# Modulated transformer layer with gated convolution, window attention and gated feed-forward

A Trainium2 kernel in Tile, and a series of changes to it. Each change is traced through the code, then its result is given.

The kernel runs one layer over 576 tokens in two halves, holding activations as 128-partition tiles with tokens along the free dimension. The projections are built from `F32R` high and low parts by three matmuls per block, as in `mm3`, and the feed-forward up-projection uses seven block products per pair, taken in `S_ORDER`, except that the first `N_PRE` pairs take products 1 and 2 early. Most weight chunks arrive by DMA in four `wraw` slots, and `split_unit` turns them, unless `hold` names other tiles, into `whi` and `wlo` tiles a few units ahead of the matmuls. PSUM is divided among the one-bank tags `m0`, `m1`, `s2`, `s3` and the two-bank tags `cva` and `sa`, each with a single slot. The scheduler orders engines by tile dependences and slot releases, except in the `tc.manual_schedule` stretches, where the order of the code is kept on the named engines.

## The inputs

The reference program's inputs, by name, type and shape:

~~~text
x_prompt: float32 [1, 512, 1024]
x_sample: float32 [1, 64, 1024]
cache_k: float32 [1, 1, 128, 4, 64]
cache_v: float32 [1, 1, 128, 4, 64]
cache_conv: float32 [1, 1, 30, 1024]
c_prompt: float32 [1, 1024]
c_sample: float32 [1, 1024]
rel_table: float32 [32, 16]
w_ada: float32 [1, 1024, 6144]
b_ada: float32 [1, 6144]
norm1_g: float32 [1, 1024]
norm2_g: float32 [1, 1024]
w_in: float32 [1, 1024, 5632]
sink: float32 [1, 16]
w_attn_out: float32 [1, 1024, 1024]
dw_w: float32 [1, 31, 1024]
dw_b: float32 [1, 1024]
conv_ln_g: float32 [1, 1024]
conv_ln_b: float32 [1, 1024]
w_conv_out: float32 [1, 1024, 1024]
w_out: float32 [1, 1024, 1024]
w_ffn_up: float32 [1, 1024, 5632]
w_ffn_down: float32 [1, 2816, 1024]
final_g: float32 [1024]
~~~

## The kernel

This version passes the check below. Parts that the changes do not touch are left out, as marked.

~~~python
import math
from contextlib import ExitStack
import numpy as np
import concourse.bass as bass
import concourse.tile as tile
from concourse import mybir
from concourse._compat import with_exitstack
from concourse.masks import make_identity
F32 = mybir.dt.float32
BF16 = mybir.dt.bfloat16
F32R = mybir.dt.float32r
AF = mybir.ActivationFunctionType
ALU = mybir.AluOpType
PSUM = bass.MemoryType.PSUM
DRAM = bass.MemoryType.DRAM
P = 128
D = 1024
KT = D // P
NS = 64
NP = 512
NT = NS + NP
CA = 320
CB = NT - CA
HALF = ((0, CA), (CA, NT))
SEG = (((0, NS, 1), (NS, CA, 0)), ((CA, NT, 0),))
HB = NT // 2
HALF2 = ((0, HB), (HB, NT))
SEG2 = (((0, NS, 1), (NS, HB, 0)), ((HB, NT, 0),))
NCH = NT // 64
DFF = 2816
FT = DFF // P
CW = 31
HIST = CW - 1
ZW = HIST + NS + HIST + NP
YW = NT + HIST
EPS = 1e-6
WINDOW = 128
BAND = WINDOW + 64
NB_KEYS = WINDOW + NT
NBLK = NB_KEYS // 64
V_N1, V_N2, V_NF, V_LG, V_LB, V_DB, V_BA, V_DW, V_SK, V_CT = 0, 8, 16, 24, 32, 40, 48, 96, 344, 352
V_W = 368
SH1, SC1, GT1, SH2, SC2, GT2 = 0, 8, 16, 24, 32, 40
N_EARLY = 4
SIDE = 5
LOADS = (0, -1, 1, 2, 3, -2, 4, 5, 6, 7)
ROW_SH = (0, 6)
ROW_AT = 4
COL_SH = tuple(k for k in range(KT) if k not in ROW_SH)
ENG = mybir.EngineType
TAPS = (2, 1, 1)
EARLY, LESS = 8, 2
FCH = ((0, 8), (8, 16), (16, 22))
N_PRE = 8
S_ORDER = (1, 6, 2, 5, 7, 3, 4)
LO_V = ((6, 7), (6, 5, 7, 3))
H2_FROM = 3
ROWS, ROWS_AT = 6, 3
N_GLU = [("g", i) if s == 0 else ("a", i) for i in range(8) for s in range(2)]
N_P0 = [("v", 0), ("k", 0)] + [("q", i) for i in range(4)]
N_P1 = [("v", 1), ("k", 1)] + [("q", 4 + i) for i in range(4)]
N_GA = [("ga", i) for i in range(8)]
N_GB = [("gb", i) for i in range(8)]
N_IN = N_GLU + N_P0 + N_P1 + N_GB[:N_EARLY] + N_GA + N_GB[N_EARLY:]
@with_exitstack
def layer_kernel(ctx: ExitStack, tc: tile.TileContext, a):
    nc = tc.nc
    cp = ctx.enter_context(tc.tile_pool(name="cp", bufs=1))
    ps = ctx.enter_context(tc.tile_pool(name="ps", bufs=1, space=PSUM))
    dr = ctx.enter_context(tc.tile_pool(name="dr", bufs=1, space=DRAM))
    def sb(shape, tag, dt=F32, bufs=1):
        return cp.tile(shape, dt, tag=tag, name=tag, bufs=bufs)
    def bank(tag):
        return ps.tile([P, 512], F32, tag=tag, name=tag)
    def bank2(tag):
        return ps.tile([P, 2, 512], F32, tag=tag, name=tag)
    vec = sb([P, V_W], "vec")
    nc.sync.dma_start(out=vec, in_=a["vec"])
    one = sb([P, P], "one")
    nc.vector.memset(one, 1.0)
    crow = []
    for g in range(2):
        t = sb([P, D], f"kv{2 + g}")
        (nc.vector if g else nc.gpsimd).memset(t, 0.0)
        nc.sync.dma_start(out=t[0:1], in_=a["crow"][:, D * g : D * g + D])
        crow.append(t)
    ident = sb([P, P], "ident")
    make_identity(nc, ident)
# ... lines 89 to 93 left out
    nc.vector.memset(zc, 0.0)
    zr = sb([P, 1], "zr", F32R)
    nc.vector.tensor_copy(out=zr, in_=zc)
    epsc = sb([P, 1], "epsc")
    nc.vector.memset(epsc, EPS)
    def rstd_rows(out, sqs, n, mk, whole=True):
        c = {CA: 80, CB: 128, HB: 96}[n]
        m = n // c
        st = out[:c, 504 : 504 + m]
        rs = sb([P, 4], "rs", bufs=2)[:c, :m]
        dgs = []
        def zero():
            nc.tensor.matmul(st, lhsT=one1[:, :c], rhs=zc[0:1].to_broadcast([1, m]), start=True, stop=False)
        def add(sq, last):
            for j in range(m):
                nc.tensor.matmul(
                    st[:, j : j + 1], lhsT=sq[:, j * c : j * c + c], rhs=ones[:, 0:1], start=False, stop=last and j == m - 1
                )
        def root():
            nc.scalar.activation(out=rs, in_=st, func=AF.Sqrt, bias=epsc[:c])
            nc.vector.reciprocal(out=rs, in_=rs)
            dg = mk()[:c, :n].rearrange("p (j x) -> p j x", x=c)
            dgs.append(dg)
            for j in range(m):
                if j % 2:
                    nc.scalar.activation(out=dg[:, j], in_=ident[:c, :c], func=AF.Copy, scale=rs[:, j : j + 1])
                else:
                    nc.vector.tensor_scalar(out=dg[:, j], in0=ident[:c, :c], scalar1=rs[:, j : j + 1], scalar2=None, op0=ALU.mult)
        def spread():
            for j in range(m):
                nc.tensor.matmul(out[:, j * c : j * c + c], lhsT=one[:c], rhs=dgs[0][:, j], start=True, stop=True)
            return out[:, :n]
        zero()
        if not whole:
            return add, root, spread
        for i, sq in enumerate(sqs):
            add(sq, i == len(sqs) - 1)
        root()
        return spread()
    def to_psum(cbs, g, tag):
        t = bank2(tag).rearrange("p a b -> p (a b)")
        nc.scalar.copy(out=t, in_=cbs[g])
        cbs[g] = t
    def shift_split(x, o, hi, lo, f, h):
        for s0, s1, g in SEG[h]:
            xs = x[:, s0 - o : s1 - o]
            nc.scalar.activation(out=hi[:, s0:s1], in_=xs, func=AF.Identity, bias=ada[:, f, g : g + 1])
            nc.vector.scalar_tensor_tensor(
                out=lo[:, s0:s1], in0=xs, scalar=ada[:, f, g : g + 1], in1=hi[:, s0:s1].bitcast(F32),
                op0=ALU.add, op1=ALU.subtract,
            )
    def vcol(o, i):
        return vec[:, o + i : o + i + 1]
# ... lines 147 to 155 left out
    for i, (key, _, nk) in enumerate(chunks):
        for k0 in range(0, nk, 4):
            units.append((i, key, k0, min(4, nk - k0), None))
    def add_chunk(key, src, nk, split=True):
        chunks.append((key, src, nk))
        if split:
            for k0 in range(0, nk, 4):
                units.append((len(chunks) - 1, key, k0, min(4, nk - k0), None))
    oldest = {}
    def add_pair(i):
        for x, kind in enumerate("gu"):
            add_chunk(("f" + kind, i), a["w_up"][2 * i + x], KT, False)
        c = len(chunks) - 1
        for m in S_ORDER:
            if i < N_PRE and m < 3:
                continue
            oldest[len(units)] = c if m == 4 else c - 1
            units.append((c, ("st", i, m), 0, 4, (c, m)))
    pre0 = len(chunks)
    for i in range(N_PRE):
        add_chunk(("pre", i), a["w_up"][2 * i], KT, False)
    first_two = [x for i in range(N_PRE + 1) for x in ((i, 1), (i - 1, 2)) if 0 <= x[0] < N_PRE]
    for i, m in first_two:
        oldest[len(units)] = pre0 + max(0, i - (m == 1))
        units.append((pre0 + i, ("st", i, m), 0, 4, (pre0 + i + 1, m)))
    for c, (f0, f1) in enumerate(FCH):
        for i in range(f0, f1):
            add_pair(i)
        for h in range(2 if c == len(FCH) - 1 else 1):
            for n in range(8):
                add_chunk(("fd", n, c, h), a["w_dn"][n][:, f0:f1], f1 - f0)
    units[: 2 * SIDE] = units[0 : 2 * SIDE : 2] + units[1 : 2 * SIDE : 2]
    last_unit = {u[1]: j for j, u in enumerate(units)}
    raws, split = {}, {}
    state = {"raw": 0, "unit": 0}
    RAW, SPL = 4, 4
    hold = {}
    def load_raw():
        i = state["raw"]
        key, src, nk = chunks[i]
        t = sb([P, KT, P], "wraw", bufs=RAW)
        nc.sync.dma_start(out=t[:, :nk], in_=src)
        raws[i] = t
        state["raw"] = i + 1
    sums = {}
    def pair_source(c, m):
        if m in (1, 2):
            return raws[c - 1][:, 4 * m - 4 : 4 * m]
        if m == 4:
            return raws[c][:, 4:8]
        g0, g1, u0, u1 = (raws[c - 1 + x // 2][:, 4 * (x % 2) : 4 * (x % 2) + 4] for x in range(4))
        def total(op, x, y):
            t = pair_sum()
            op(out=t, in0=x, in1=y)
            return t
        if m == 6:
            sums[c, 5] = total(nc.vector.tensor_add, u0, u1)
            sums[c, 6] = total(nc.vector.tensor_sub, sums[c, 5], g0)
        elif m == 7:
            sums[c, 7] = total(nc.vector.tensor_sub, g0, u0)
        elif m == 3:
            sums[c, 3] = total(nc.vector.tensor_sub, g1, sums[c, 6])
        return sums[c, m]
    n_sum = [0]
    def pair_sum():
        n_sum[0] += 1
        return ft([P, 4, P], f"wx{n_sum[0] % 4}")
    def split_unit():
        i, key, k0, n, pair = units[state["unit"]]
        while state["raw"] <= i:
            load_raw()
        src = pair_source(*pair) if pair else raws[i][:, k0 : k0 + n]
        where = hold.get((key, k0))
        if where is None:
            hi = sb([P, 4, P], "whi", F32R, bufs=SPL)[:, :n]
            lo = sb([P, 4, P], "wlo", F32R, bufs=SPL)[:, :n]
        else:
            hi, lo = where()
        nc.scalar.copy(out=hi, in_=src)
        last = key[0] == "fd" and key[2] == len(FCH) - 1
        eng = nc.vector if last or (pair and pair[1] in LO_V[key[1] >= FCH[0][1]]) else nc.gpsimd
        eng.tensor_sub(out=lo, in0=src, in1=hi.bitcast(F32))
        split[key, k0] = (hi, lo)
        state["unit"] += 1
    def weights(key, ahead=2):
        while state["unit"] <= min(len(units) - 1, last_unit[key] + ahead):
            split_unit()
        most = units[last_unit[key]][0] + 1 + RAW
        if state["unit"] < len(units):
            most = min(most, oldest.get(state["unit"], units[state["unit"]][0]) + RAW)
        while state["raw"] < min(len(chunks), most):
            load_raw()
        def w(k, whole=False):
            hi, lo = split[key, k // 4 * 4]
            return hi.rearrange("p k n -> p (k n)") if whole else (hi[:, k % 4], lo[:, k % 4])
        return w
    def mm3(out, w, k, xh, xl, first, last, again=False):
        hi, lo = w(k)
        nc.tensor.matmul(out, lhsT=hi, rhs=xh, start=first, stop=False, skip_group_check=again)
        nc.tensor.matmul(out, lhsT=hi, rhs=xl, start=False, stop=False, skip_group_check=again)
        nc.tensor.matmul(out, lhsT=lo, rhs=xh, start=False, stop=last, skip_group_check=again)
    mmtags = {"l": ["m0", "m1"], "i": 0}
    def mmbank():
        l = mmtags["l"]
        mmtags["i"] += 1
        return bank(l[mmtags["i"] % len(l)])
    def gemm(key, xs, halves=(0, 1)):
        out = []
        for h in halves:
            w = weights(key, 1 + h)
            b = mmbank()
            n = HALF[h][1] - HALF[h][0]
            for k in range(KT):
                xh, xl = xs(k, h)
                mm3(b[:, :n], w, k, xh, xl, k == 0, k == KT - 1)
            out.append(b[:, :n])
        return out
    with tc.tile_pool(name="sp", bufs=1) as sp:
        def st(shape, tag, dt=F32, bufs=1):
            return sp.tile(shape, dt, tag=tag, name=tag, bufs=bufs)
        wat = {}
        def load_wat(k):
            if k % 4 < 2:
                q = sb([P, 2, D], f"qa{2 + k % 4}")
                t = [q[:, 0], q[:, 1].rearrange("p (i n) -> p i n", n=P)]
            else:
# ... lines 282 to 289 left out
        def load_first(k0):
            for i in range(SIDE):
                nc.sync.dma_start(out=raws[i][:, k0 : k0 + 4], in_=a["w_in"][i][:, k0 : k0 + 4])
        def in_pair(tags):
            return tuple(sb([P, 4, P], t, F32R) for t in tags)
        def in_kv(j):
            t = sb([P, 2, 4, P], f"kv{j}", F32R)
            return t[:, 0], t[:, 1]
# ... lines 298 to 316 left out
        FULL = ((0, NS, 1), (NS, NT, 0))
        cdram = dr.tile([2, D], F32, tag="cdram", name="cdram")
# ... lines 319 to 327 left out
        rstd = sb([P, NT], "gbr2")
        def ada_cols(out, wt, cbt, dumps, gs=(0, 1)):
            for g in gs:
                nc.vector.scalar_tensor_tensor(
                    out=dumps[g], in0=wt, scalar=1.0, in1=cbt[g], op0=ALU.mult, op1=ALU.mult,
                    accum_out=out[:, g : g + 1],
                )
        def scales(which, src, bias, norm, k0, k1):
            for k in range(k0, k1):
                nc.vector.scalar_tensor_tensor(
                    out=sc_a[:, which, k], in0=src[:, k], scalar=bias[:, k : k + 1],
                    in1=vcol(norm, k).to_broadcast([P, 2]), op0=ALU.add, op1=ALU.mult,
                )
        def ada_col(k):
            if k in ROW_SH:
                return
            for i in range(KT):
                nc.tensor.matmul(
                    cols[:, 2 * k : 2 * k + 2], lhsT=wat[k][1][:, i], rhs=ct[:, i], start=i == 0, stop=i == KT - 1
                )
        def make_t(k):
            for s0, s1, g in FULL:
                nc.vector.scalar_tensor_tensor(
                    out=xt[k][:, s0:s1], in0=xt[k][:, s0:s1], scalar=sc_a[:, 0, k, g : g + 1],
                    in1=rstd[:, s0:s1], op0=ALU.mult, op1=ALU.mult,
                )
        def shift(k):
            f = SH1 + k
            src = cols[:, 2 * k : 2 * k + 2]
            if k in ROW_SH:
                src = ada[:, f]
                if k == 0:
                    ada_cols(src, wat[k][1], cbs, dumps)
            if k == 0:
                nc.vector.tensor_scalar_add(out=ada[:, f], in0=src, scalar1=vcol(V_BA, f))
            else:
                nc.scalar.activation(out=ada[:, f], in_=src, func=AF.Identity, bias=vcol(V_BA, f))
        def scale(k):
            if k == 0:
                nc.vector.tensor_scalar(
                    out=sc_a[:, 0, k], in0=sc1[:, k], scalar1=vcol(V_N1, k), scalar2=bsn[:, k : k + 1],
                    op0=ALU.mult, op1=ALU.add,
                )
                return
            nc.scalar.activation(
                out=sc_a[:, 0, k], in_=sc1[:, k], func=AF.Identity, scale=vcol(V_N1, k), bias=bsn[:, k : k + 1]
            )
        def row(k, g):
            if k < KT:
                ada_cols(sc1[:, k], wat[k][0], cbs, dumps, (g,))
        def make_h(k):
            f = SH1 + k
            make_t(k)
            for s0, s1, g in FULL:
                nc.scalar.activation(
                    out=hh[k][:, s0:s1], in_=xt[k][:, s0:s1], func=AF.Identity, bias=ada[:, f, g : g + 1]
                )
            row(k + 1, 0)
            row(k + 1, 1)
            for s0, s1, g in FULL:
                nc.vector.scalar_tensor_tensor(
                    out=hl[k][:, s0:s1], in0=xt[k][:, s0:s1], scalar=ada[:, f, g : g + 1],
                    in1=hh[k][:, s0:s1].bitcast(F32), op0=ALU.add, op1=ALU.subtract,
                )
            if k == ROW_AT:
                for n in ROW_SH[1:]:
                    ada_cols(ada[:, SH1 + n], wat[n][1], cbs, dumps)
        def kpass(k, i):
            first, last = k == 0 and i == 0, k == KT - 1 and i == 2
            for h, (c0, c1) in enumerate(HALF):
                for t in range(SIDE):
                    if accs[t][h] is None:
                        continue
                    w = split[chunks[t][0], k // 4 * 4][1 if i == 1 else 0][:, k % 4]
                    x = hl[k] if i == 2 else hh[k]
                    nc.tensor.matmul(
                        accs[t][h], lhsT=w, rhs=x[:, c0:c1], start=first and h == 0, stop=last and (h == 0 or t % 2 == 1)
                    )
        with tc.manual_schedule(engines={ENG.PE, ENG.DVE, ENG.Activation, ENG.Pool}):
            nc.scalar.activation(out=ct, in_=vec[:, V_CT : V_CT + 16].rearrange("p (k g) -> p k g", g=2), func=AF.Silu)
            nc.vector.scalar_tensor_tensor(
                out=bsn, in0=vec[:, V_BA + SC1 : V_BA + SC1 + 8], scalar=1.0, in1=vec[:, V_N1 : V_N1 + 8],
                op0=ALU.add, op1=ALU.mult,
            )
            def broadcast(g):
                t = bank2("cva" if g else "sa")
                for j in range(2):
                    nc.tensor.matmul(
                        t[:, j], lhsT=one, rhs=crow[g][:, 512 * j : 512 * j + 512], start=True, stop=True
                    )
                nc.scalar.activation(out=cb[:, g], in_=t.rearrange("p a b -> p (a b)"), func=AF.Silu)
            for k in range(KT):
                sq = sb([P, NT], f"z{4 + k % 4}")
                if k == 1:
                    nc.gpsimd.tensor_mul(out=sq, in0=xt[k], in1=xt[k])
                else:
                    nc.scalar.activation(out=sq, in_=xt[k], func=AF.Square)
                if k in (5, 7):
                    broadcast(k // 7)
                if k == 1:
                    nc.vector.tensor_add(out=ssum, in0=sq0, in1=sq)
                elif k > 1:
                    nc.vector.tensor_add(out=ssum, in0=ssum, in1=sq)
                sq0 = sq
            warm = st([P, 1], "warm")
            nc.scalar.activation(out=warm, in_=epsc, func=AF.Sqrt)
            tails = bank2("sa")
            for j in range(2):
                nc.tensor.matmul(tails[:, j], lhsT=zr.to_broadcast([P, P]), rhs=zr.to_broadcast([P, 512]), start=True, stop=False)
            cols = bank("s3")
            idle = bank("s2")
            outs = [bank("m0"), bank("m1")]
            def keep_up(n):
                for _ in range(n):
                    nc.tensor.matmul(idle, lhsT=zr.to_broadcast([P, P]), rhs=zr.to_broadcast([P, 512]), start=True, stop=True)
            keep_up(6)
            parts_ = [rstd_rows(outs[h], None, c1 - c0, lambda h=h: sb([P, CA], f"gbr{1 - h}" if h else "lsum"), False) for h, (c0, c1) in enumerate(HALF)]
            for h, (c0, c1) in enumerate(HALF):
                parts_[h][0](ssum[:, c0:c1], True)
            ada_cols(sc1[:, 0], wat[0][0], cbs, dumps)
            scale(0)
            keep_up(4)
            split_unit()
            for h in range(2):
                parts_[h][1]()
            for h, (c0, c1) in enumerate(HALF):
                nc.scalar.copy(out=rstd[:, c0:c1], in_=parts_[h][2]())
                split_unit()
                if h == 0:
                    keep_up(4)
            for _ in range(SIDE - 3):
                split_unit()
            ada_col(0)
            shift(0)
            make_h(0)
            keep_up(8)
            ada_col(1)
            cva = bank2("cva")
            acc_a = [bank("m0"), bank("m1"), bank("s2"), cva[:, 0], cva[:, 1]]
            acc_b = [tails[:, j // 2, CB * (j % 2) : CB * (j % 2) + CB] for j in range(4)]
            accs = [[acc_a[t][:, :CA], acc_b[t] if t < len(acc_b) else None] for t in range(SIDE)]
            for k in range(KT):
                n = k + 1
                if n < KT:
                    scale(n)
                    shift(n)
                    make_h(n)
                for i in range(3):
                    if i == 2 and k + 2 < KT:
                        ada_col(k + 2)
                    kpass(k, i)
                for _ in range({1: 3, 2: 2}.get(k, 0)):
                    split_unit()
        nc.sync.dma_start(out=cdram.rearrange("g d -> (g d)").unsqueeze(0), in_=cb[0:1].rearrange("p g d -> p (g d)"))
    def hx(k, h):
        c0, c1 = HALF[h]
        return hh[k][:, c0:c1], hl[k][:, c0:c1]
    zt = [sb([P, ZW], f"z{i}") for i in range(8)]
    cc = sb([P, 8, HIST], "gbr1")
    nc.sync.dma_start(out=cc, in_=a["ccT"])
    for i in range(8):
        nc.gpsimd.tensor_copy(out=zt[i][:, 0:HIST], in_=cc[:, i])
        nc.gpsimd.memset(zt[i][:, HIST + NS : 2 * HIST + NS], 0.0)
    ncv = sb([P, 8, 2, HIST], "ncv")
    mid = ctx.enter_context(ExitStack())
    ap_ = mid.enter_context(tc.tile_pool(name="ap", bufs=1))
    def at(shape, tag, dt=F32, bufs=1):
        return ap_.tile(shape, dt, tag=tag, name=tag, bufs=bufs)
    Z_P = 2 * HIST + NS
    sgs = {}
    def evac_g(h, b):
        c0, c1 = HALF[h]
        if h == 0:
            sgs[0] = at([P, NT], "sv")
        nc.scalar.activation(out=sgs[0][:, c0:c1], in_=b, func=AF.Sigmoid)
    def evac_a(i, h, b):
        z, s = zt[i], sgs[0]
# ... lines 505 to 514 left out
    cvtags = {"l": ["cva", "sa"]}
    def run_bg(n, first=None):
        for x in range(n):
            while pending and len(active) < len(cvtags["l"]):
# ... lines 519 to 534 left out
    def conv_done(i, acc):
        nc.scalar.copy(out=zt[i][:, 0:NS], in_=acc[:, 0:NS])
        nc.scalar.copy(out=zt[i][:, NS:NT], in_=acc[:, NS + HIST : YW])
        done.append(i)
        if len(done) == 2:
            ln["sum"] = sb([P, NT], "lsum")
            nc.gpsimd.tensor_add(out=ln["sum"], in0=zt[done[0]][:, :NT], in1=zt[i][:, :NT])
        elif len(done) > 2:
            nc.gpsimd.tensor_add(out=ln["sum"], in0=ln["sum"], in1=zt[i][:, :NT])
# ... lines 544 to 557 left out
    def run_pbg(n):
        for _ in range(min(n, len(pbg))):
            pbg.pop(0)()
# ... lines 561 to 580 left out
    rbd = dr.tile([16, 64 * 255], F32, tag="rbd", name="rbd")
# ... lines 582 to 594 left out
    def proj(kind, i, halves=(0, 1)):
        for h in halves:
            products(kind, i, h)()
# ... lines 598 to 626 left out
    def gbs(i):
        return 4 + (i // 2 + 2) % 4
# ... lines 629 to 668 left out
    def put_k(p, src, c0):
        n = src.shape[-1]
        for s in range(2):
            r = slice(64 * s, 64 * s + 64)
            dst = kh[p][r, s, c0 : c0 + n]
            nc.scalar.copy(out=dst, in_=src[r])
            nc.vector.tensor_sub(out=kl[p][r, s, c0 : c0 + n], in0=src[r], in1=dst.bitcast(F32))
    def put_v(p, src, b0, n, compact=False):
        for s in range(2):
            r = slice(64 * s, 64 * s + 64)
            x = src[r] if compact else src[r, :, 64 * s : 64 * s + 64]
            dst = vh[p][r, b0 : b0 + n, 64 * s : 64 * s + 64]
            nc.scalar.copy(out=dst, in_=x)
            nc.vector.tensor_sub(out=vl[p][r, b0 : b0 + n, 64 * s : 64 * s + 64], in0=x, in1=dst.bitcast(F32))
    def evac_kv_out(t, p, h, b):
        if h == 0:
            nc.scalar.copy(out=t[:, p, 0:64], in_=b[:, 0:64])
        else:
            nc.scalar.copy(out=t[:, p, 64:192], in_=b[:, CB - 128 : CB])
    def evac_k(p, h, b):
        put_k(p, b, WINDOW + HALF[h][0])
        evac_kv_out(ko, p, h, b)
    vds = {}
    def evac_v(p, h, b):
# ... lines 693 to 701 left out
        for c in range(c0, c1, 4):
            late.append(lambda wait=False, c=c, n=min(4, c1 - c): turn_v(p, vd, c, n, wait))
    late = []
    def turn_v(p, vd, c, n, wait):
        t = bank("s3")
        for x in range(n):
            nc.tensor.transpose(t[:, x * P : (x + 1) * P], vd[:, c + x].rearrange("p a b -> p (a b)"), ident)
        put = lambda: put_v(p, t[:, : n * P].rearrange("p (c x) -> p c x", x=P), 2 + c, n)
        return put if wait else put()
    def evac_q(j, h, b):
        p, i = j // 4, j % 4
        c0, c1 = HALF[h]
        src = b.rearrange("p (c t) -> p c t", t=64)
        dh = qh[p][:, c0 // 64 : c1 // 64, i]
        nc.scalar.activation(out=dh, in_=src, func=AF.Copy, scale=-0.125)
        nc.vector.scalar_tensor_tensor(
            out=ql[p][:, c0 // 64 : c1 // 64, i], in0=src, scalar=-0.125, in1=dh.bitcast(F32),
            op0=ALU.mult, op1=ALU.subtract,
        )
    def chunk_range(ch):
        b0 = 0 if ch == 0 else max(3, ch)
        j0 = 0 if ch <= 0 else max(0, 3 - ch)
        return b0, j0
# ... lines 725 to 763 left out
    def transposes(p, ch, u):
        _, j0 = chunk_range(ch)
        if u == 0:
            pts[0] = bank2("sa").rearrange("p a b -> p (a b)")[:, : 3 * 256].rearrange("p (j u x) -> p j u x", u=2, x=P)
        for j in range(j0, 3):
            nc.tensor.transpose(pts[0][:, j, u], probs[u][:, j].rearrange("p a b -> p (a b)"), ident)
    def parts(ch):
        _, j0 = chunk_range(ch)
        pt = pts[0]
        ph = at([P, 3, 2, P], "ph", F32R)
        pl = at([P, 3, 2, P], "pl", F32R)
        nc.scalar.copy(out=ph[:, j0:3], in_=pt[:, j0:3])
        nc.vector.tensor_sub(out=pl[:, j0:3], in0=pt[:, j0:3], in1=ph[:, j0:3].bitcast(F32))
        return ph, pl
# ... lines 778 to 853 left out
    with tc.tile_pool(name="lp", bufs=1) as lp:
        def lt(shape, tag, dt=F32, bufs=1):
            return lp.tile(shape, dt, tag=tag, name=tag, bufs=bufs)
# ... lines 857 to 862 left out
        for j, f in enumerate([GT1 + k for k in range(8)] + [SH2 + k for k in range(8)] + [SC2 + k for k in range(8)]):
            ada_todo.append((KT + len(ROW_SH) + j, f))
        def ada_bg(wait=None):
            j, f = ada_todo.pop(0)
            t = lt([P, D], "wat2", bufs=2)
            if wait is not None:
                nc.vector.tensor_copy(out=t[:, 0:1], in_=wait[:, 0:1])
            nc.sync.dma_start(out=t, in_=a["w_ada_n"][j])
            ada_cols(ada[:, f], t, cbs, [dump2, dump2])
            nc.vector.tensor_scalar_add(out=ada[:, f], in0=ada[:, f], scalar1=vcol(V_BA, f))
        mmtags["l"] = ["m0", "m1", "s2", "s3"]
        def ln_mean():
            mu = bank2("sa")
            for h, (c0, c1) in enumerate(HALF):
                nc.tensor.matmul(mu[:, h, : c1 - c0], lhsT=ones, rhs=ln["sum"][:, c0:c1], start=True, stop=True)
            ln["mu"] = mu
# ... lines 879 to 890 left out
        def ln_rstd():
            var = bank2("cva")
            ln["r"] = [
                rstd_rows(var[:, h], [t[:, c0:c1] for t in ln["sq"]], c1 - c0, lambda: lt([P, NT], "ltmp", bufs=2))
                for h, (c0, c1) in enumerate(HALF)
            ]
# ... lines 897 to 908 left out
        def att(k, h):
            p, i = k // 4, k % 4
            c0, c1 = HALF[h]
            return qh[p][:, c0 // 64 : c1 // 64, i], ql[p][:, c0 // 64 : c1 // 64, i]
# ... lines 913 to 932 left out
        def cx(k, h):
            c0, c1 = HALF[h]
            return ch_[k][:, c0:c1], cl_[k][:, c0:c1]
# ... lines 936 to 938 left out
        def in_kv(j, part):
            if part == 0:
                kvw[j] = [sb([P, 2, 4, P], f"kv{2 * j + x}", F32R) for x in range(2)]
            return kvw[j][0][:, part], kvw[j][1][:, part]
# ... lines 943 to 961 left out
    fp = ctx.enter_context(tc.tile_pool(name="fp", bufs=1))
    def ft(shape, tag, dt=F32, bufs=1):
        if tag.startswith("gbr"):
            return sb(shape, tag, dt)
        return fp.tile(shape, dt, tag=tag, name=tag, bufs=bufs)
    def tt():
        return ft([P, HB], "t", bufs=12)
    xtags = ["wx0", "wx1", "wx2", "wx3", "gbr0", "gbr1", "gbr2", "f21"]
    for j in range(2):
        for part in range(2):
            tg = xtags[4 * j + 2 * part : 4 * j + 2 * part + 2]
            hold[("wo", 6 + j), 4 * part] = lambda tg=tg: tuple(ft([P, 4, P], t, F32R) for t in tg)
    x1 = []
    for k in range(8):
        t = sb([P, NT], f"z{k}")
        nc.sync.dma_start(out=t, in_=a["xT"][:, k])
        x1.append(t)
    def mx(k, h):
        c0, c1 = HALF2[h]
        return mh[k][:, c0:c1], ml[k][:, c0:c1]
    def residual(n, h, b, kind, ssq=None):
        c0, c1 = HALF2[h]
        for s0, s1, g in SEG2[h]:
            nc.vector.scalar_tensor_tensor(
                out=x1[n][:, s0:s1], in0=b[:, s0 - c0 : s1 - c0], scalar=ada[:, kind + n, g : g + 1],
                in1=x1[n][:, s0:s1], op0=ALU.mult, op1=ALU.add,
            )
        if ssq is None:
            return
        q = sb([P, CA], ("ko", "vo")[h])[:, :HB] if n == 0 else tt()
        nc.scalar.activation(out=q, in_=x1[n][:, c0:c1], func=AF.Square)
        if n % 7 == 0:
            ssq.append(q)
        else:
            nc.gpsimd.tensor_add(out=ssq[0], in0=ssq[0], in1=q)
    def half_rstd(h, ssq, tag):
        return rstd_rows(bank(tag), ssq, HB, lambda: sb([P, CA], "lsum"))
    def product(out, w, xs, n, first=True):
        for k in range(n):
            mm3(out, w, k, *xs(k), first and k == 0, k == n - 1, not first)
    half = lambda t: (t[:, :HB], t[:, HB:])
    parts_of = {}
    for j in range(4):
        for m, i in ((1, j), (2, 4 + j), (6, 8 + j), (5, 12 + j)):
            parts_of[m, j] = half(sb([P, NT], f"h{i}", F32R))
    for x, m in enumerate((7, 3, 4)):
        for j in range(4):
            if j % 2 == 0:
                kvt = sb([P, 4, HB], f"kv{2 * x + j // 2}", F32R)
            parts_of[m, j] = (kvt[:, 2 * (j % 2)], kvt[:, 2 * (j % 2) + 1])
    n_part = [0]
    def make_parts(m, j, src):
        hi, lo = parts_of[m, j]
        nc.scalar.copy(out=hi, in_=src)
        (nc.gpsimd if m in (7, 4) else nc.vector).tensor_sub(out=lo, in0=src, in1=hi.bitcast(F32))
    def make_h2(k, h, r, x):
        c0, c1 = HALF2[h]
        for s0, s1, g in SEG2[h]:
            nc.vector.scalar_tensor_tensor(
                out=x[:, s0 - c0 : s1 - c0], in0=x1[k][:, s0:s1], scalar=sc_a[:, 1, k, g : g + 1],
                in1=r[:, s0 - c0 : s1 - c0], op0=ALU.mult, op1=ALU.mult,
            )
        for s0, s1, g in SEG2[h]:
            xs = x[:, s0 - c0 : s1 - c0]
            nc.scalar.activation(out=xs, in_=xs, func=AF.Identity, bias=ada[:, SH2 + k, g : g + 1])
    def wo(n, h):
        w = weights(("wo", n), 1 + h)
        b = mmbank()[:, :HB]
        product(b, w, lambda k: mx(k, h), KT)
        return b
    mmtags["l"] = ["m0", "m1", "s2", "s3"]
    r2, ssqs = [None, None], [[], []]
    b0 = ft([P, 8, HB], "b0")
    for n in range(8):
        residual(n, 0, wo(n, 0), GT1, ssqs[0])
    for n in range(8):
        residual(n, 1, wo(n, 1), GT1, ssqs[1])
        if n == H2_FROM - 1:
            r2[0] = half_rstd(0, ssqs[0], "cva")
        if n >= H2_FROM:
            k = n - H2_FROM
            make_h2(k, 0, r2[0], b0[:, k])
            make_parts(1 + k // 4, k % 4, b0[:, k])
    r2[1] = half_rstd(1, ssqs[1], "sa")
    for k in range(8 - H2_FROM, 8):
        make_h2(k, 0, r2[0], b0[:, k])
        make_parts(1 + k // 4, k % 4, b0[:, k])
    def st_product(out, i, m, first, ahead=2):
        product(out, weights(("st", i, m), ahead), lambda j: parts_of[m, j], 4, first)
    early = {}
    ones_ = [sb([P, 4, HB], f"kv{6 + x}") for x in range(2)]
    for i, m in first_two:
        if m == 1:
            early[i] = [bank(("m0", "m1", "s2", "s3")[i % 4])[:, :HB], ones_[i // 4][:, i % 4]]
        bk, t = early[i]
        st_product(bk, i, m, m == 1)
        if m == 1:
            nc.scalar.copy(out=t, in_=bk)
        else:
            early[i] = t, tt()
            nc.scalar.activation(out=early[i][1], in_=bk, func=AF.Silu)
    b1 = [sb([P, 8, HB], f"qa{x}") for x in (1, 3)]
    h01, h11 = (lambda j: b1[0][:, j]), (lambda j: b1[1][:, j])
    t1, t2 = (lambda j: b1[0][:, 4 + j]), (lambda j: b1[1][:, 4 + j])
    for j in range(4):
        make_h2(j, 1, r2[1], h01(j))
        make_h2(4 + j, 1, r2[1], h11(j))
        nc.vector.tensor_sub(out=t1(j), in0=h01(j), in1=b0[:, j])
        nc.vector.tensor_sub(out=t2(j), in0=h11(j), in1=t1(j))
        make_parts(6, j, t2(j))
    for j in range(4):
        make_parts(5, j, t1(j))
    for j in range(4):
        nc.vector.tensor_sub(out=h01(j), in0=h11(j), in1=h01(j))
        make_parts(7, j, h01(j))
    for j in range(4):
        make_parts(3, j, h11(j))
    for j in range(4):
        nc.vector.tensor_sub(out=t2(j), in0=b0[:, 4 + j], in1=t2(j))
        make_parts(4, j, t2(j))
    cb3 = {}
    def gate_start():
        for g in range(2):
            cb3[g] = sb([P, KT, P], "wraw", bufs=RAW).rearrange("p k n -> p (k n)")
            nc.sync.dma_start(out=cb3[g], in_=cdram[g].partition_broadcast(P))
            to_psum(cb3, g, ("cva", "sa")[g])
    dump3 = sb([P, D], "lsum", BF16)
    def gate_row(k):
        t = sb([P, KT, P], "wraw", bufs=RAW).rearrange("p k n -> p (k n)")
        nc.sync.dma_start(out=t, in_=a["w_ada_n"][KT + len(ROW_SH) + 24 + k])
        ada_cols(ada[:, GT2 + k], t, cb3, [dump3, dump3])
        nc.vector.tensor_scalar_add(out=ada[:, GT2 + k], in0=ada[:, GT2 + k], scalar1=vcol(V_BA, GT2 + k))
    acts = {}
    def up(i):
        c1, c6, c5, c7 = (bank(t)[:, :HB] for t in ("m0", "m1", "s2", "s3"))
        def six():
            st_product(c6, i, 6, True)
        if i < N_PRE:
            u, sil = early[i]
            six()
        else:
            u, sil = tt(), tt()
            st_product(c1, i, 1, True)
            nc.scalar.copy(out=u, in_=c1)
            six()
            st_product(c1, i, 2, False)
            nc.scalar.activation(out=sil, in_=c1, func=AF.Silu)
        x = i % 8
        if x % 4 == 0:
            fq[:] = [sb([P, 4, NT], f"qa{x // 4 + 2 * y}", F32R) for y in range(2)]
        acts[i] = hi, lo = fq[0][:, x % 4], fq[1][:, x % 4]
        def act(t, bk, s):
            s0, s1 = HALF2[t]
            nc.vector.tensor_mul(out=bk, in0=bk, in1=s)
            nc.scalar.copy(out=hi[:, s0:s1], in_=bk)
            nc.vector.tensor_sub(out=lo[:, s0:s1], in0=bk, in1=hi[:, s0:s1].bitcast(F32))
        nc.vector.tensor_add(out=u, in0=c6, in1=u)
        st_product(c5, i, 5, True)
        v = tt()
        nc.vector.tensor_add(out=v, in0=c5, in1=u)
        st_product(c7, i, 7, True)
        nc.vector.tensor_add(out=v, in0=c7, in1=v)
        st_product(c5, i, 3, False)
        nc.vector.tensor_add(out=c5, in0=c5, in1=u)
        nc.scalar.activation(out=c5, in_=c5, func=AF.Silu)
        st_product(c7, i, 4, False)
        act(1, c5, v)
        nc.vector.tensor_add(out=c7, in0=c7, in1=u)
        act(0, c7, sil)
    fq = [None, None]
    n_dn = [0]
    def down(out, n, c, h, k0=0, k1=None, wh=0):
        f0, f1 = FCH[c]
        k1 = f1 - f0 if k1 is None else k1
        w = weights(("fd", n, c, wh), 2)
        s0, s1 = HALF2[h]
        for k in range(k0, k1):
            hi, lo = acts[f0 + k]
            mm3(out, w, k, hi[:, s0:s1], lo[:, s0:s1], k == 0, k == f1 - f0 - 1)
    for c in range(len(FCH) - 1):
        for i in range(*FCH[c]):
            up(i)
        mmtags["i"] = 3
        if c == 0:
            yt = [ft([P, 8, HB], "b0"), *(sb([P, 4, HB], f"kv{6 + x}") for x in range(2))]
            ysum = [[yt[0][:, n] for n in range(8)], [yt[1 + n // 4][:, n % 4] for n in range(8)]]
            gate_start()
        for n in range(8):
            for h in range(2):
                b = mmbank()[:, :HB]
                down(b, n, c, h)
                if c == 0:
                    nc.scalar.copy(out=ysum[h][n], in_=b)
                else:
                    nc.vector.tensor_add(out=ysum[h][n], in0=b, in1=ysum[h][n])
                    residual(n, h, ysum[h][n], GT2)
            if c == 0:
                gate_row(n)
    c = len(FCH) - 1
    for i in range(*FCH[c]):
        up(i)
    mmtags["i"] = 3
    ssqs = [[], []]
    for n in range(8):
        b = mmbank()[:, :HB]
        down(b, n, c, 0)
        residual(n, 0, b, GT2, ssqs[0])
    rst = [rstd_rows(bank(("cva", "sa")[h]), None, HB, lambda: tt(), False) for h in range(2)]
    def stats(h, i):
        rst[h][0](ssqs[h][i], i == 1)
    for n in range(7):
        b = mmbank()[:, :HB]
        down(b, n, c, 1, wh=1)
        residual(n, 1, b, GT2, ssqs[1])
        if n == 0:
            stats(0, 0)
            stats(0, 1)
            rst[0][1]()
        if n == 1:
            r = rst[0][2]()
            for k in range(8):
                nc.vector.scalar_tensor_tensor(
                    out=x1[k][:, :HB], in0=x1[k][:, :HB], scalar=vcol(V_NF, k), in1=r, op0=ALU.mult, op1=ALU.mult,
                )
                nc.sync.dma_start(out=a["o_y"][:, k, :HB], in_=x1[k][:, :HB])
    b = mmbank()[:, :HB]
    weights(("fd", 7, c, 1))
    with tc.manual_schedule(engines={ENG.PE, ENG.DVE, ENG.Activation, ENG.Pool}):
        nc.scalar.activation(out=sb([P, 4], "rs", bufs=2)[:, 0:1], in_=ssqs[1][0][:, 0:1], func=AF.Sqrt)
        for k in range(5, 7):
            nc.scalar.activation(out=x1[k][:, HB:], in_=x1[k][:, HB:], func=AF.Copy, scale=vcol(V_NF, k))
        down(b, 7, c, 1, wh=1)
        stats(1, 0)
        residual(7, 1, b, GT2, ssqs[1])
        stats(1, 1)
        rst[1][1]()
        r = rst[1][2]()
        y = sb([P, 8, HB], "qa1")
        for k in (0, 1, 2, 3, 4, 7):
            nc.vector.scalar_tensor_tensor(
                out=y[:, k], in0=x1[k][:, HB:], scalar=vcol(V_NF, k), in1=r, op0=ALU.mult, op1=ALU.mult,
            )
            if k == 0:
                rc = tt()
                nc.scalar.copy(out=rc, in_=r)
                for j in range(5, 7):
                    nc.gpsimd.tensor_mul(out=y[:, j], in0=x1[j][:, HB:], in1=rc)
            for k0, k1 in {0: [(0, 1)], 2: [(1, 3), (5, 7)], 4: [(3, 5)], 7: [(7, 8)]}.get(k, []):
                nc.sync.dma_start(out=a["o_y"][:, k0:k1, HB:], in_=y[:, k0:k1])
def rel_buckets():
    rel = np.arange(256, dtype=np.int64) - (WINDOW + 63)
    nb, max_exact = 16, 8
    n = np.abs(rel)
    nf = np.maximum(n, 1).astype(np.float32)
    large = max_exact + (
        np.log(nf / np.float32(max_exact)) / np.float32(math.log(128 / max_exact)) * np.float32(nb - max_exact)
    ).astype(np.int32)
    large = np.minimum(large, nb - 1)
    return np.where(rel > 0, nb, 0) + np.where(n < max_exact, n, large)
def kernel(**inputs):
# ... lines 1222 to 1226 left out
    def tiles(w):
        k, n = w.shape
        return cont(w.reshape(k // P, P, n // P, P).transpose(2, 1, 0, 3))
    def cols(v):
        return v.reshape(-1, P).T
# ... lines 1232 to 1285 left out
    for k, v in arrays.items():
        aps[k] = nc.dram_tensor(k, v.shape, mybir.dt.from_np(v.dtype), kind="ExternalInput").ap()
    for k, s in outs.items():
        aps[k] = nc.dram_tensor(k, s, F32, kind="ExternalOutput").ap()
# ... lines 1290 to 1294 left out
    tail = np.asarray(r["o_cache"])
    def kv(o, old):
        t = np.asarray(o).transpose(2, 1, 0).reshape(192, 4, 64)
        new_s = cat([old.reshape(64, 4, 64), t[:64]], axis=0)
        return cont(t[64:])[None, None], new_s[None, None]
# ... lines 1300 to 1306 left out
~~~

## The check

Each version is built for the chip and then run in the instruction-level simulator with its race detector on. The run must end, and the outputs must be finite and agree with the reference within bounds. A version can fail by a data race (a PSUM bank conflict among them), a semaphore race, a deadlock, NaN or inf, wrong values, a read of memory that it has not written, or a refusal by the build. The simulator fills memory that was never written with NaN and refuses most reads of bytes that still belong to an earlier tile. Tile gives a tile its slot at its first write; tiles of one tag take their slots in the order in which the code first writes them, while other ready work may be reordered; a deadlock over slots is found when the kernel is built.

## Change 1, to the kernel above

~~~diff
--- before.py
+++ after.py
@@ -53,7 +53,7 @@
 FCH = ((0, 8), (8, 16), (16, 22))
 N_PRE = 8
 S_ORDER = (1, 6, 2, 5, 7, 3, 4)
-LO_V = ((6, 7), (6, 5, 7, 3))
+LO_V = ((6, 7), (6, 5, 7))
 H2_FROM = 3
 ROWS, ROWS_AT = 6, 3
 N_GLU = [("g", i) if s == 0 else ("a", i) for i in range(8) for s in range(2)]
@@ -204,15 +204,15 @@
         if m == 4:
             return raws[c][:, 4:8]
         g0, g1, u0, u1 = (raws[c - 1 + x // 2][:, 4 * (x % 2) : 4 * (x % 2) + 4] for x in range(4))
-        def total(op, x, y):
-            t = pair_sum()
+        def total(op, x, y, tag=None):
+            t = bank(tag).rearrange("p (k n) -> p k n", n=P) if tag else pair_sum()
             op(out=t, in0=x, in1=y)
             return t
         if m == 6:
             sums[c, 5] = total(nc.vector.tensor_add, u0, u1)
-            sums[c, 6] = total(nc.vector.tensor_sub, sums[c, 5], g0)
+            sums[c, 6] = total(nc.vector.tensor_sub, sums[c, 5], g0, "cva")
         elif m == 7:
-            sums[c, 7] = total(nc.vector.tensor_sub, g0, u0)
+            sums[c, 7] = total(nc.vector.tensor_sub, g0, u0, "sa")
         elif m == 3:
             sums[c, 3] = total(nc.vector.tensor_sub, g1, sums[c, 6])
         return sums[c, m]
@@ -1009,18 +1009,26 @@
             if j % 2 == 0:
                 kvt = sb([P, 4, HB], f"kv{2 * x + j // 2}", F32R)
             parts_of[m, j] = (kvt[:, 2 * (j % 2)], kvt[:, 2 * (j % 2) + 1])
-    n_part = [0]
-    def make_parts(m, j, src):
+    def make_parts(m, j, src, shift=None):
         hi, lo = parts_of[m, j]
-        nc.scalar.copy(out=hi, in_=src)
-        (nc.gpsimd if m in (7, 4) else nc.vector).tensor_sub(out=lo, in0=src, in1=hi.bitcast(F32))
-    def make_h2(k, h, r, x):
+        if shift is None:
+            nc.scalar.copy(out=hi, in_=src)
+            nc.vector.tensor_sub(out=lo, in0=src, in1=hi.bitcast(F32))
+            return
+        nc.scalar.activation(out=hi, in_=src, func=AF.Identity, bias=shift)
+        nc.vector.scalar_tensor_tensor(
+            out=lo, in0=src, scalar=shift, in1=hi.bitcast(F32), op0=ALU.add, op1=ALU.subtract
+        )
+    def scale_h2(k, h, r, x):
         c0, c1 = HALF2[h]
         for s0, s1, g in SEG2[h]:
             nc.vector.scalar_tensor_tensor(
                 out=x[:, s0 - c0 : s1 - c0], in0=x1[k][:, s0:s1], scalar=sc_a[:, 1, k, g : g + 1],
                 in1=r[:, s0 - c0 : s1 - c0], op0=ALU.mult, op1=ALU.mult,
             )
+    def make_h2(k, h, r, x):
+        c0, c1 = HALF2[h]
+        scale_h2(k, h, r, x)
         for s0, s1, g in SEG2[h]:
             xs = x[:, s0 - c0 : s1 - c0]
             nc.scalar.activation(out=xs, in_=xs, func=AF.Identity, bias=ada[:, SH2 + k, g : g + 1])
@@ -1042,7 +1050,6 @@
             k = n - H2_FROM
             make_h2(k, 0, r2[0], b0[:, k])
             make_parts(1 + k // 4, k % 4, b0[:, k])
-    r2[1] = half_rstd(1, ssqs[1], "sa")
     for k in range(8 - H2_FROM, 8):
         make_h2(k, 0, r2[0], b0[:, k])
         make_parts(1 + k // 4, k % 4, b0[:, k])
@@ -1050,35 +1057,51 @@
         product(out, weights(("st", i, m), ahead), lambda j: parts_of[m, j], 4, first)
     early = {}
     ones_ = [sb([P, 4, HB], f"kv{6 + x}") for x in range(2)]
-    for i, m in first_two:
-        if m == 1:
-            early[i] = [bank(("m0", "m1", "s2", "s3")[i % 4])[:, :HB], ones_[i // 4][:, i % 4]]
-        bk, t = early[i]
-        st_product(bk, i, m, m == 1)
-        if m == 1:
-            nc.scalar.copy(out=t, in_=bk)
-        else:
-            early[i] = t, tt()
-            nc.scalar.activation(out=early[i][1], in_=bk, func=AF.Silu)
-    b1 = [sb([P, 8, HB], f"qa{x}") for x in (1, 3)]
-    h01, h11 = (lambda j: b1[0][:, j]), (lambda j: b1[1][:, j])
-    t1, t2 = (lambda j: b1[0][:, 4 + j]), (lambda j: b1[1][:, 4 + j])
-    for j in range(4):
-        make_h2(j, 1, r2[1], h01(j))
-        make_h2(4 + j, 1, r2[1], h11(j))
-        nc.vector.tensor_sub(out=t1(j), in0=h01(j), in1=b0[:, j])
-        nc.vector.tensor_sub(out=t2(j), in0=h11(j), in1=t1(j))
-        make_parts(6, j, t2(j))
-    for j in range(4):
-        make_parts(5, j, t1(j))
-    for j in range(4):
-        nc.vector.tensor_sub(out=h01(j), in0=h11(j), in1=h01(j))
-        make_parts(7, j, h01(j))
-    for j in range(4):
-        make_parts(3, j, h11(j))
-    for j in range(4):
-        nc.vector.tensor_sub(out=t2(j), in0=b0[:, 4 + j], in1=t2(j))
-        make_parts(4, j, t2(j))
+    def early_products(todo):
+        for i, m in todo:
+            if m == 1:
+                early[i] = [bank(("m0", "m1", "s2", "s3")[i % 4])[:, :HB], ones_[i // 4][:, i % 4]]
+            bk, t = early[i]
+            st_product(bk, i, m, m == 1)
+            if m == 1:
+                nc.scalar.copy(out=t, in_=bk)
+            else:
+                early[i] = t, tt()
+                nc.scalar.activation(out=early[i][1], in_=bk, func=AF.Silu)
+    x01, x11 = (sb([P, 4, HB], f"qa{x}") for x in (1, 3))
+    sh2 = lambda k: ada[:, SH2 + k, 0:1]
+    dsh = sb([P, 4], "rs", bufs=2)
+    nc.vector.tensor_sub(out=dsh, in0=ada[:, SH2 + 4 : SH2 + 8, 0], in1=ada[:, SH2 : SH2 + 4, 0])
+    with tc.manual_schedule(engines={ENG.PE}):
+        add, root, spread = rstd_rows(bank("sa"), None, HB, lambda: sb([P, CA], "lsum"), False)
+        early_products(first_two[:1])
+        for x, sq in enumerate(ssqs[1]):
+            add(sq, x == len(ssqs[1]) - 1)
+        root()
+        early_products(first_two[1:2])
+        r = spread()
+        for j in range(4):
+            scale_h2(j, 1, r, x01[:, j])
+            scale_h2(4 + j, 1, r, x11[:, j])
+        for j in range(4):
+            tj = bank2(("cva", "sa")[j % 2])
+            t1, t2 = tj[:, 0, :HB], tj[:, 1, :HB]
+            nc.vector.scalar_tensor_tensor(
+                out=t1, in0=x01[:, j], scalar=sh2(j), in1=b0[:, j], op0=ALU.add, op1=ALU.subtract
+            )
+            nc.vector.scalar_tensor_tensor(
+                out=t2, in0=x11[:, j], scalar=sh2(4 + j), in1=t1, op0=ALU.add, op1=ALU.subtract
+            )
+            make_parts(6, j, t2)
+            make_parts(5, j, t1)
+            nc.vector.tensor_sub(out=t2, in0=b0[:, 4 + j], in1=t2)
+            nc.vector.scalar_tensor_tensor(
+                out=t1, in0=x11[:, j], scalar=dsh[:, j : j + 1], in1=x01[:, j], op0=ALU.add, op1=ALU.subtract
+            )
+            make_parts(7, j, t1)
+            make_parts(3, j, x11[:, j], sh2(4 + j))
+            make_parts(4, j, t2)
+        early_products(first_two[2:])
     cb3 = {}
     def gate_start():
         for g in range(2):
~~~

The change moves two pair sums into PSUM tiles of tags `cva` and `sa`, rebuilds the second half's parts around PSUM temporaries, and places that stretch under `tc.manual_schedule` for the PE. Two things are to be checked: whether the fixed PE order leaves `spread()` and every early product waiting only on earlier work, and whether `sums[c, 6]` can obtain the `cva` slot while `gate_row` still needs `cb3`.

Inside `with tc.manual_schedule(engines={ENG.PE}):` the PE order is the zeroing matmul, pair 0's first product, six `add` matmuls (two squares, three groups of 96 columns), pair 1's first product, three `spread()` matmuls, then 14 early products. The tiles in `ssqs[1]`, `parts_of[1, j]` and `parts_of[2, j]` are traced before the block, and of the PE's results `root()` needs only the `add` sums. Each entry waits on earlier work, so this place holds.

`gate_start()` puts `cb3[0]` in the single `cva` slot, and all eight `gate_row` calls read it. In the seventh-index `down` of chunk 0, `weights(("fd", n, c, wh), 2)` also splits `("st", 8, 1)` and `("st", 8, 6)`. The latter writes `sums[c, 6]` into `cva`, before `gate_row(7)` in the code.

By then the gate and up chunks of pairs 8 and 9 fill all four `wraw` slots, and `gate_row(7)` needs one. Pair 8's chunks are still to be read by `sums[c, 6]` and by the `sa` sum, which waits for `cb3[1]`; pair 9's sums queue behind. Sum waits for row, row for `wraw`, `wraw` for sum.

Verdict: it deadlocks.

Result: the version deadlocked.

~~~text
DeadlockException: Deadlock detected!
Tile sa_8553 (needed by I-8554, InstTensorTensor from kernel.py::209) is waiting for a slot of tag 'sa' (without tag= or offset=, a tile's tag is its name) of pool 'ps' (bufs=1); all of that tag's slots are held by sa_7972.
Tile cva_8450 (needed by I-8451, InstTensorTensor from kernel.py::209) is waiting for a slot of tag 'cva' (without tag= or offset=, a tile's tag is its name) of pool 'ps' (bufs=1); all of that tag's slots are held by cva_7968.
Tile wraw_8509 (needed by I-8510, InstDMACopy from kernel.py::1114) is waiting for a slot of tag 'wraw' (without tag= or offset=, a tile's tag is its name) of pool 'cp' (bufs=4); all of that tag's slots are held by wraw_8251, wraw_8318, wraw_8385, wraw_8456.
[cut]
~~~

## Change 2, to the kernel above

~~~diff
--- before.py
+++ after.py
@@ -53,7 +53,7 @@
 FCH = ((0, 8), (8, 16), (16, 22))
 N_PRE = 8
 S_ORDER = (1, 6, 2, 5, 7, 3, 4)
-LO_V = ((6, 7), (6, 5, 7, 3))
+LO_V = ((6, 7), (6, 5, 7))
 H2_FROM = 3
 ROWS, ROWS_AT = 6, 3
 N_GLU = [("g", i) if s == 0 else ("a", i) for i in range(8) for s in range(2)]
@@ -204,15 +204,15 @@
         if m == 4:
             return raws[c][:, 4:8]
         g0, g1, u0, u1 = (raws[c - 1 + x // 2][:, 4 * (x % 2) : 4 * (x % 2) + 4] for x in range(4))
-        def total(op, x, y):
-            t = pair_sum()
+        def total(op, x, y, tag=None):
+            t = bank(tag).rearrange("p (k n) -> p k n", n=P) if tag else pair_sum()
             op(out=t, in0=x, in1=y)
             return t
         if m == 6:
             sums[c, 5] = total(nc.vector.tensor_add, u0, u1)
-            sums[c, 6] = total(nc.vector.tensor_sub, sums[c, 5], g0)
+            sums[c, 6] = total(nc.vector.tensor_sub, sums[c, 5], g0, "cva")
         elif m == 7:
-            sums[c, 7] = total(nc.vector.tensor_sub, g0, u0)
+            sums[c, 7] = total(nc.vector.tensor_sub, g0, u0, "sa")
         elif m == 3:
             sums[c, 3] = total(nc.vector.tensor_sub, g1, sums[c, 6])
         return sums[c, m]
@@ -1009,18 +1009,26 @@
             if j % 2 == 0:
                 kvt = sb([P, 4, HB], f"kv{2 * x + j // 2}", F32R)
             parts_of[m, j] = (kvt[:, 2 * (j % 2)], kvt[:, 2 * (j % 2) + 1])
-    n_part = [0]
-    def make_parts(m, j, src):
+    def make_parts(m, j, src, shift=None):
         hi, lo = parts_of[m, j]
-        nc.scalar.copy(out=hi, in_=src)
-        (nc.gpsimd if m in (7, 4) else nc.vector).tensor_sub(out=lo, in0=src, in1=hi.bitcast(F32))
-    def make_h2(k, h, r, x):
+        if shift is None:
+            nc.scalar.copy(out=hi, in_=src)
+            nc.vector.tensor_sub(out=lo, in0=src, in1=hi.bitcast(F32))
+            return
+        nc.scalar.activation(out=hi, in_=src, func=AF.Identity, bias=shift)
+        nc.vector.scalar_tensor_tensor(
+            out=lo, in0=src, scalar=shift, in1=hi.bitcast(F32), op0=ALU.add, op1=ALU.subtract
+        )
+    def scale_h2(k, h, r, x):
         c0, c1 = HALF2[h]
         for s0, s1, g in SEG2[h]:
             nc.vector.scalar_tensor_tensor(
                 out=x[:, s0 - c0 : s1 - c0], in0=x1[k][:, s0:s1], scalar=sc_a[:, 1, k, g : g + 1],
                 in1=r[:, s0 - c0 : s1 - c0], op0=ALU.mult, op1=ALU.mult,
             )
+    def make_h2(k, h, r, x):
+        c0, c1 = HALF2[h]
+        scale_h2(k, h, r, x)
         for s0, s1, g in SEG2[h]:
             xs = x[:, s0 - c0 : s1 - c0]
             nc.scalar.activation(out=xs, in_=xs, func=AF.Identity, bias=ada[:, SH2 + k, g : g + 1])
@@ -1042,7 +1050,6 @@
             k = n - H2_FROM
             make_h2(k, 0, r2[0], b0[:, k])
             make_parts(1 + k // 4, k % 4, b0[:, k])
-    r2[1] = half_rstd(1, ssqs[1], "sa")
     for k in range(8 - H2_FROM, 8):
         make_h2(k, 0, r2[0], b0[:, k])
         make_parts(1 + k // 4, k % 4, b0[:, k])
@@ -1050,35 +1057,51 @@
         product(out, weights(("st", i, m), ahead), lambda j: parts_of[m, j], 4, first)
     early = {}
     ones_ = [sb([P, 4, HB], f"kv{6 + x}") for x in range(2)]
-    for i, m in first_two:
-        if m == 1:
-            early[i] = [bank(("m0", "m1", "s2", "s3")[i % 4])[:, :HB], ones_[i // 4][:, i % 4]]
-        bk, t = early[i]
-        st_product(bk, i, m, m == 1)
-        if m == 1:
-            nc.scalar.copy(out=t, in_=bk)
-        else:
-            early[i] = t, tt()
-            nc.scalar.activation(out=early[i][1], in_=bk, func=AF.Silu)
-    b1 = [sb([P, 8, HB], f"qa{x}") for x in (1, 3)]
-    h01, h11 = (lambda j: b1[0][:, j]), (lambda j: b1[1][:, j])
-    t1, t2 = (lambda j: b1[0][:, 4 + j]), (lambda j: b1[1][:, 4 + j])
-    for j in range(4):
-        make_h2(j, 1, r2[1], h01(j))
-        make_h2(4 + j, 1, r2[1], h11(j))
-        nc.vector.tensor_sub(out=t1(j), in0=h01(j), in1=b0[:, j])
-        nc.vector.tensor_sub(out=t2(j), in0=h11(j), in1=t1(j))
-        make_parts(6, j, t2(j))
-    for j in range(4):
-        make_parts(5, j, t1(j))
-    for j in range(4):
-        nc.vector.tensor_sub(out=h01(j), in0=h11(j), in1=h01(j))
-        make_parts(7, j, h01(j))
-    for j in range(4):
-        make_parts(3, j, h11(j))
-    for j in range(4):
-        nc.vector.tensor_sub(out=t2(j), in0=b0[:, 4 + j], in1=t2(j))
-        make_parts(4, j, t2(j))
+    def early_products(todo):
+        for i, m in todo:
+            if m == 1:
+                early[i] = [bank(("m0", "m1", "s2", "s3")[i % 4])[:, :HB], ones_[i // 4][:, i % 4]]
+            bk, t = early[i]
+            st_product(bk, i, m, m == 1)
+            if m == 1:
+                nc.scalar.copy(out=t, in_=bk)
+            else:
+                early[i] = t, tt()
+                nc.scalar.activation(out=early[i][1], in_=bk, func=AF.Silu)
+    x01, x11 = (sb([P, 4, HB], f"qa{x}") for x in (1, 3))
+    sh2 = lambda k: ada[:, SH2 + k, 0:1]
+    dsh = sb([P, 4], "rs", bufs=2)
+    nc.vector.tensor_sub(out=dsh, in0=ada[:, SH2 + 4 : SH2 + 8, 0], in1=ada[:, SH2 : SH2 + 4, 0])
+    if True:
+        add, root, spread = rstd_rows(bank("sa"), None, HB, lambda: sb([P, CA], "lsum"), False)
+        early_products(first_two[:1])
+        for x, sq in enumerate(ssqs[1]):
+            add(sq, x == len(ssqs[1]) - 1)
+        root()
+        early_products(first_two[1:2])
+        r = spread()
+        for j in range(4):
+            scale_h2(j, 1, r, x01[:, j])
+            scale_h2(4 + j, 1, r, x11[:, j])
+        for j in range(4):
+            tj = bank2(("cva", "sa")[j % 2])
+            t1, t2 = tj[:, 0, :HB], tj[:, 1, :HB]
+            nc.vector.scalar_tensor_tensor(
+                out=t1, in0=x01[:, j], scalar=sh2(j), in1=b0[:, j], op0=ALU.add, op1=ALU.subtract
+            )
+            nc.vector.scalar_tensor_tensor(
+                out=t2, in0=x11[:, j], scalar=sh2(4 + j), in1=t1, op0=ALU.add, op1=ALU.subtract
+            )
+            make_parts(6, j, t2)
+            make_parts(5, j, t1)
+            nc.vector.tensor_sub(out=t2, in0=b0[:, 4 + j], in1=t2)
+            nc.vector.scalar_tensor_tensor(
+                out=t1, in0=x11[:, j], scalar=dsh[:, j : j + 1], in1=x01[:, j], op0=ALU.add, op1=ALU.subtract
+            )
+            make_parts(7, j, t1)
+            make_parts(3, j, x11[:, j], sh2(4 + j))
+            make_parts(4, j, t2)
+        early_products(first_two[2:])
     cb3 = {}
     def gate_start():
         for g in range(2):
~~~

The change puts two pair sums into PSUM tiles of tags `cva` and `sa` and rebuilds the second half's parts with PSUM temporaries, leaving the order to the scheduler. Two things are to be checked: whether the `cva` tile of a pair split ahead during `down` can get its slot without waiting on itself through `gate_row` and `wraw`, and whether no `nc.gpsimd` subtraction reads a PSUM source.

In the unit list, the two units of `("fd", 7, 0, 0)` are followed by `("st", 8, 1)` and `("st", 8, 6)`. With two units ahead, the last `down` index of chunk 0 splits both, so `sums[c, 6]` asks for `cva` before `gate_row(7)` is traced. The one `cva` slot holds `cb3[0]`, which `gate_row(7)` still reads through `ada_cols`.

The row's own tile has tag `wraw`, with `RAW` equal to 4. Indices 4 to 7 each loaded one chunk past the `fd` chunks: gate 8, up 8, gate 9, up 9. Gate 8 is read by `sums[c, 6]` itself. Up 8 is read by `sums[c, 7]`, whose tag `sa` is held by `cb3[1]` until the same row. Pair 9's sums come later in both tags. All four slots stay taken, and the circle closes.

As for GpSimd, `make_parts` now subtracts only on `nc.vector`, and both entries of `LO_V` contain 6 and 7, the two sums in PSUM. Sums 5 and 3 stay in `wx` tiles in SBUF. The Trainium skill's PSUM page bars GpSimd from PSUM, and that rule is kept; the slot circle alone stops the build.

Verdict: it deadlocks.

Result: the version deadlocked.

~~~text
DeadlockException: Deadlock detected!
Tile sa_8550 (needed by I-8551, InstTensorTensor from kernel.py::209) is waiting for a slot of tag 'sa' (without tag= or offset=, a tile's tag is its name) of pool 'ps' (bufs=1); all of that tag's slots are held by sa_7969.
Tile cva_8447 (needed by I-8448, InstTensorTensor from kernel.py::209) is waiting for a slot of tag 'cva' (without tag= or offset=, a tile's tag is its name) of pool 'ps' (bufs=1); all of that tag's slots are held by cva_7965.
Tile wraw_8506 (needed by I-8507, InstDMACopy from kernel.py::1114) is waiting for a slot of tag 'wraw' (without tag= or offset=, a tile's tag is its name) of pool 'cp' (bufs=4); all of that tag's slots are held by wraw_8248, wraw_8315, wraw_8382, wraw_8453.
[cut]
~~~

## Change 3, to the kernel above

~~~diff
--- before.py
+++ after.py
@@ -1048,18 +1048,19 @@
         make_parts(1 + k // 4, k % 4, b0[:, k])
     def st_product(out, i, m, first, ahead=2):
         product(out, weights(("st", i, m), ahead), lambda j: parts_of[m, j], 4, first)
-    early = {}
-    ones_ = [sb([P, 4, HB], f"kv{6 + x}") for x in range(2)]
-    for i, m in first_two:
-        if m == 1:
-            early[i] = [bank(("m0", "m1", "s2", "s3")[i % 4])[:, :HB], ones_[i // 4][:, i % 4]]
-        bk, t = early[i]
-        st_product(bk, i, m, m == 1)
-        if m == 1:
-            nc.scalar.copy(out=t, in_=bk)
-        else:
-            early[i] = t, tt()
-            nc.scalar.activation(out=early[i][1], in_=bk, func=AF.Silu)
+    def first_tokens(i, bk, between=None):
+        st_product(bk, i, 1, True)
+        one_ = tt()
+        nc.scalar.copy(out=one_, in_=bk)
+        if between:
+            between()
+        st_product(bk, i, 2, False)
+        sil = tt()
+        nc.scalar.activation(out=sil, in_=bk, func=AF.Silu)
+        return one_, sil
+    early = []
+    for i in range(N_PRE):
+        early.append(first_tokens(i, bank(("m0", "m1", "s2", "s3")[i % 4])[:, :HB]))
     b1 = [sb([P, 8, HB], f"qa{x}") for x in (1, 3)]
     h01, h11 = (lambda j: b1[0][:, j]), (lambda j: b1[1][:, j])
     t1, t2 = (lambda j: b1[0][:, 4 + j]), (lambda j: b1[1][:, 4 + j])
~~~

The change replaces the interleaved early products with `first_tokens`, which finishes one pair at a time and keeps both results in `tt()` tiles. Two things are to be checked: whether the twelve slots of tag `t` cover all early tiles that stay live until `up`, and whether the `whi` and `wlo` slots suffice when products are consumed in an order other than that of `first_two`.

`first_tokens` takes two `tt()` tiles per pair, `one_` and `sil`, and `N_PRE` is 8, so 16 tiles are asked of a tag with 12 slots. Both are kept in `early` until `up(i)`, where `u` is last read by `nc.vector.tensor_add(out=c7, in0=c7, in1=u)` and `sil` by `act(0, c7, sil)`. Pairs 0 to 5 take all 12.

Pair 6's `nc.scalar.copy(out=one_, in_=bk)` wants the thirteenth. Its `bk` holds the single `s2` slot until that copy, its second product and its Silu are done. `up(0)` needs `s2` for `c5` and `s3` for `c7`; `s3` goes to pair 7's `bk`, whose own `one_` queues behind pair 6's. So no slot of `t` is released before `up(0)` passes `c7`, and `up(0)` cannot pass before a slot of `t` is released.

For the weights, up to pair 5 the call for `(i, 2)` splits through list index 2i+4. Live then are `(i+1, 1)`, `(i, 2)`, `(i+2, 1)` and `(i+1, 2)`: four against `SPL` of 4, and the product needs none beyond them. At the same call pair 6 has four live, the last being `("st", 0, 6)`, and pair 7 has three. That place holds; the `t` circle is the deadlock.

Verdict: it deadlocks.

Result: the version deadlocked.

~~~text
DeadlockException: Deadlock detected!
Tile t_6958 (needed by I-6959, InstTensorCopy from kernel.py::1054) is waiting for a slot of tag 't' (without tag= or offset=, a tile's tag is its name) of pool 'fp' (bufs=12); all of that tag's slots are held by t_6724, t_6746, t_6763, t_6785, t_6802, t_6824, t_6841, t_6863, t_6880, t_6902, t_6919, t_6941.
Tile s2_7098 (needed by I-7129, InstMatmult from kernel.py::254) is waiting for a slot of tag 's2' (without tag= or offset=, a tile's tag is its name) of pool 'ps' (bufs=1); all of that tag's slots are held by s2_6943.
Tile wraw_7147 (needed by I-7148, InstDMACopy from kernel.py::197) is waiting for a slot of tag 'wraw' (without tag= or offset=, a tile's tag is its name) of pool 'cp' (bufs=4); all of that tag's slots are held by wraw_6905, wraw_6944, wraw_6987, wraw_7127.
[cut]
~~~

## Change 4, to the kernel above

~~~diff
--- before.py
+++ after.py
@@ -1150,13 +1150,7 @@
             for h in range(2):
                 b = mmbank()[:, :HB]
                 down(b, n, c, h)
-                if c == 0:
-                    nc.scalar.copy(out=ysum[h][n], in_=b)
-                else:
-                    nc.vector.tensor_add(out=ysum[h][n], in0=b, in1=ysum[h][n])
-                    residual(n, h, ysum[h][n], GT2)
-            if c == 0:
-                gate_row(n)
+                residual(n, h, b, GT2)
     c = len(FCH) - 1
     for i in range(*FCH[c]):
         up(i)
~~~

The change drops the `ysum` accumulation and the `gate_row` calls, and passes each `down` product of the first two chunks straight to `residual`. Two things are to be checked: whether every `GT2` column of `ada` that `residual` reads has been written by then, and whether each chunk's product is added into `x1` exactly once with the gate applied.

`residual` multiplies by `ada[:, kind + n, g : g + 1]`, and with `kind` equal to `GT2` that is columns 40 to 47. `shift` fills columns 0 to 7, and the 24 `ada_todo` entries fill `GT1`, `SH2` and `SC2`, columns 16 to 39. The eight gate rows are fetched inside `gate_row`, whose `ada_cols(ada[:, GT2 + k], t, cb3, [dump3, dump3])` writes their columns. The diff deletes the call `gate_row(n)`. `gate_start()` still copies `cb3` to PSUM, with nothing entered after it that uses it.

On the second place, `down` starts each bank at `k == 0` and stops it at `k == f1 - f0 - 1`, so each bank holds one chunk's product. The chunks of 8, 8 and 6 cover all 22 blocks, and each `(n, h)` meets `residual` once per chunk. Up to rounding, adding gated products separately equals gating their sum, so this place holds.

The fault is the gate itself. The first call, `n` and `h` both 0 in chunk 0, takes segment `(0, NS, 1)` and reads `ada[:, 40, 1:2]`, which was never written. The simulator refuses that read; a chip would scale by stale bytes.

Verdict: it reads memory that it has not written, or goes out of bounds.

Result: the version read memory that it had not written, or went out of bounds.

~~~text
RuntimeError: Attempt to read data for sbuf tensor ada_88 (id: 16) accessed memory that's uninitialized
~~~
